# A change to a kernel

A Trainium2 kernel in raw Bass. Each change is traced through the code before it is run; then its result is given, and at the end why.

## The inputs

From the reference program:

~~~python
D_MODEL = 1024
BATCH = 1
SEQ = 512
DEPTH = 1
HEAD_DIM = 128
MIX_WIDTH = D_MODEL
GDN_WIDTH = MIX_WIDTH // 2
RET_WIDTH = MIX_WIDTH - GDN_WIDTH
GDN_HEADS = GDN_WIDTH // HEAD_DIM
RET_HEADS = RET_WIDTH // HEAD_DIM
SHORT_CONV = 4
FFN_CONV = 3
D_FF = ((8 * D_MODEL // 3 + 255) // 256) * 256
CHUNK = 64
RET_ROPE_BASE = 10000.0
EPS = 1e-6
IN_SPLITS = (GDN_WIDTH, GDN_WIDTH, GDN_WIDTH, GDN_WIDTH, GDN_HEADS, GDN_HEADS,
             RET_WIDTH, RET_WIDTH, RET_WIDTH, RET_WIDTH)
IN_COLS = 4 * GDN_WIDTH + 2 * GDN_HEADS + 4 * RET_WIDTH
DEPTH_2 = 2
N_ATTN_HEADS = 8
HEAD_DIM_2 = D_MODEL // 16
ATTN_DIM = N_ATTN_HEADS * HEAD_DIM_2
Q_BLOCK = 128
FORGET_BIAS_MEAN = 3.0
POOL_WINDOWS = (2, 4, 8, 16)
N_POOL_GROUPS = len(POOL_WINDOWS)
POOL_GROUP_DIM = D_MODEL // 8
POOL_DIM = N_POOL_GROUPS * POOL_GROUP_DIM
EVEN_IN_DIM = 3 * ATTN_DIM + N_ATTN_HEADS + POOL_DIM
EVEN_MIX_DIM = ATTN_DIM + POOL_DIM
CONV_DIM = D_MODEL
CONV_WIDTH = 31
D_FF_2 = 2816
def setup_inputs(seed=0):
    out = dict(first_inputs(seed))
    for name, value in second_inputs(seed + 1).items():
        if name != "x":
            out[name + "_2"] = value
    return out
def setup_inputs(seed=0):
    import zlib
    import numpy as np
    out = dict(_drawn_inputs(seed))
    spreads = {}
    factors = {'gdn_norm_w': 5.494,
     'mlp_norm_w': 3.598,
     'even_q_norm_g_2': 5.637,
     'even_k_norm_g_2': 4.501,
     'odd_dw_b_2': 3.266,
     'odd_ln_b_2': 6.625,
     'ffn_conv_b_2': 3.185}
    for name, (base, spread) in spreads.items():
        noise = np.random.default_rng([zlib.crc32(name.encode()), seed]).standard_normal(out[name].shape)
        drawn = base * np.exp(spread * noise) if base else spread * noise
        out[name] = __import__('jax').numpy.asarray(drawn.astype(out[name].dtype))
    for name, factor in factors.items():
        out[name] = (out[name] * factor).astype(out[name].dtype)
    return out
~~~

## The kernel

This version passes the check below. Parts that the changes do not touch are left out, as marked.

~~~python
from collections import namedtuple
from contextlib import ExitStack
import numpy as np
import concourse.bass as bass
from concourse import mybir
F32 = mybir.dt.float32
F32R = mybir.dt.float32r
ALU = mybir.AluOpType
ACT = mybir.ActivationFunctionType
AX = mybir.AxisListType.X
P = 128
S = 512
D = 1024
DK = D // P
TB = S // P
F_FF = 2816
FC = F_FF // P
HEADS = 4
AH, AD = 8, 64
TAPS_GDN, TAPS_FF, TAPS_DW = 4, 3, 31
WINDOWS = (2, 4, 8, 16)
# ... lines 22 to 28 left out
RING = 4
NEG = -3.0e38
LEVELS = 5
Q = 32
NB = P // Q
ROOTS = "natural_log_exp_and_others"
SLOTS = 51
# ... lines 36 to 69 left out
    def give(self, sem):
        self.made[sem] = self.made.get(sem, 0) + 1
        self.newest = sem
        return sem
# ... lines 74 to 86 left out
ARENA = 212800 // 4 - COMMON - 24
SEMS = """cols_ready cols_rest consts_ready mix_ready mask_ready decay_ready even_ready out_stored
# ... lines 89 to 104 left out
def allocate(nc, ctx):
    def sb(name, shape, dt=F32):
        return ctx.enter_context(nc.sbuf_tensor(name, shape, dt))
    consts = sb("consts", [P, SMALL])
    return names(
# ... lines 110 to 113 left out
        eps=sb("eps", [P, 1]),
        bank=[ctx.enter_context(nc.psum_tensor(f"bank{i}", [P, S], F32)) for i in range(8)],
        raw_ready=[ctx.enter_context(nc.semaphore(f"raw_ready{i}")) for i in range(RAWS)],
        packed=[ctx.enter_context(nc.semaphore(f"packed{i}")) for i in range(KEPT)],
        shifted=[ctx.enter_context(nc.semaphore(f"shifted{i}")) for i in range(KEPT)],
        x_ready=[ctx.enter_context(nc.semaphore(f"x_ready{i}")) for i in range(DK)],
        **{s: ctx.enter_context(nc.semaphore(s)) for s in SEMS})
def col(c, name, k=0, parts=P):
    at = COL_AT[name] + k
    return c.cols[0:parts, at:at + 1]
# ... lines 124 to 127 left out
def tensor_program(c, m1, ff, m2, cf, e):
    n = Counts()
    bank = c.bank
    held = {}
    at = dict(piece=0, group=0)
    def mm(out, lhsT, rhs, start, stop):
        return e.matmul(out, lhsT, rhs, start=start, stop=stop, skip_group_check=True)
    def split_product(out, wh, wl, xh, xl, start, stop):
        mm(out, wh, xh, start, False)
        mm(out, wh, xl, False, False)
        return mm(out, wl, xh, False, stop)
    def take(j):
        if j in held:
            e.wait_ge(c.evac, held[j] + 1)
        held[j] = at["group"]
        at["group"] += 1
# ... lines 144 to 147 left out
    def piece(j, xh, xl, ks, first=True, last=True, ready=None, base=0):
        g = at["piece"]
        at["piece"] += 1
        e.wait_ge(c.lo_ready, g + 1)
        for i, k in enumerate(ks):
            if ready is not None:
                e.wait_ge(ready, base + k + 1)
            done = split_product(bank[j][:, :], c.wh[:, g % RING, i * P:(i + 1) * P], c.wl[:, g % RING, i * P:(i + 1) * P],
                                 xh[:, k, :], xl[:, k, :], first and i == 0, last and i == len(ks) - 1)
        done.then_inc(n.give(c.block_done), 1)
    def first_pair():
        at["piece"] += 2
        for j, k in [(0, 0), (0, 1), (1, 0), (1, 1)] + [(j, k) for k in range(2, DK) for j in range(2)]:
            if k == 0:
                e.wait_ge(c.lo_ready, j + 1)
            if j == 0 or k == 0:
                e.wait_ge(c.nl_ready, k + 1)
            done = split_product(bank[j][:, :], c.wh[:, j, k * P:(k + 1) * P], c.wl[:, j, k * P:(k + 1) * P],
                                 c.nh[:, k, :], c.nl[:, k, :], k == 0, k == DK - 1)
            if k == DK - 1:
                done.then_inc(n.give(c.block_done), 1)
    def token_pieces(ready=None, base=0, between=None, fn=None):
        for w in range(RING):
            g = at["piece"]
            at["piece"] += 1
            e.wait_ge(c.lo_ready, g + 1)
            if ready is not None:
                e.wait_ge(ready, base + 2 * w + 2)
            for t in range(TB):
                if w == 0:
                    take(t)
                for k in (2 * w, 2 * w + 1):
                    ts, ws = slice(t * P, (t + 1) * P), slice((k % 2) * S, (k % 2 + 1) * S)
                    done = split_product(bank[t][:, :], c.nh[:, k, ts], c.nl[:, k, ts],
                                         c.wh[:, g % RING, ws], c.wl[:, g % RING, ws], k == 0, k == DK - 1)
            done.then_inc(n.give(c.block_done), 1)
            for i in (between or {}).get(w, ()):
                fn(i)
    def token_sums(i, j=7):
        vacate(j)
        e.wait_ge(c.acc_done, (DK - 1) * (i + 1))
        mm(bank[j][:, :], c.ones[:, :], c.acc[:, :], True, True).then_inc(n.give(c.stat_done), 1)
    def root_columns(j):
        for t in range(TB):
            done = mm(bank[j][:, t:t + 1], c.r[0:8, t * P:(t + 1) * P], c.ident[0:8, 0:1], True, True)
        done.then_inc(n.give(c.rcol_done), 1)
# ... lines 194 to 209 left out
    def down_slices(j, yh, yl, ready=None, base=0):
        take(j)
        piece(j, yh, yl, range(HEADS), ready=ready, base=base)
    take(0)
    take(1)
    first_pair()
    for s in range(2, 2 * HEADS):
        take(s % 4)
        piece(s % 4, c.nh, c.nl, range(DK))
# ... lines 219 to 224 left out
    take(0)
    piece(0, c.nh, c.nl, range(DK))
# ... lines 227 to 229 left out
    def ret_scores(s):
# ... lines 231 to 233 left out
        mm(bank[2 + s % 2][:, 0:S - j * P], m1.rk[:, h, j * P:(j + 1) * P], m1.rq[:, h, j * P:S],
           True, True).then_inc(n.give(c.ret_scored), 1)
    def ret_output(s):
# ... lines 237 to 240 left out
        mm(bank[4 + h % 2][:, j * P:S], m1.rv[:, j, h * P:(h + 1) * P], m1.pt[:, s % 3, 0:S - j * P],
           j == 0, j == TB - 1).then_inc(n.give(c.ret_done), 1)
    def head_sum(i):
# ... lines 244 to 246 left out
        mm(bank[m1.sum_bank[i % 6]][:, :], c.ones[:, :], m1.hsq[i], True, True).then_inc(n.give(c.head_summed), 1)
    for i in range(12):
        j = i % 2 if i else 6
        take(j)
        piece(j, c.nh, c.nl, range(DK))
# ... lines 252 to 261 left out
        if i == 1:
            vacate(6)
            e.wait_ge(c.decay_rows, 1)
            for t in range(TB):
                done = e.transpose(bank[6][:, t * 64:(t + 1) * 64], m1.rows[0:64, t * P:(t + 1) * P], c.ident[0:64, 0:64])
            done.then_inc(n.give(c.gcols_done), 1)
        if i == 2:
            for h in (0, 1):
                if h == 1:
                    e.wait_ge(c.gcols_ready, 1)
                mm(bank[7 - h % 2][:, :], m1.select[0:64, h * P:(h + 1) * P], m1.rows[0:64, :], True, True).then_inc(n.give(c.spread), 1)
        if i == 4:
            for h in (2, 3):
                e.wait_ge(c.spread_used, h - 1)
                mm(bank[7 - h % 2][:, :], m1.select[0:64, h * P:(h + 1) * P], m1.rows[0:64, :], True, True).then_inc(n.give(c.spread), 1)
        if i == 9:
            e.wait_ge(c.spread_used, HEADS)
            for q in range(4):
                head_sum(q)
        if i == 10:
            e.wait_ge(c.ret_copied, HEADS)
            for q in range(4, 6):
                head_sum(q)
        if i == 11:
            for q in range(6, 12):
                head_sum(q)
    hs = [slice(h * P, (h + 1) * P) for h in range(HEADS)]
    def four(j, fn):
        for h in range(HEADS):
            done = fn(h, bank[j][:, hs[h]])
        return done
    def chunk_bank(t, g):
        i = 4 * t + g
# ... lines 295 to 301 stand in the diff
            t, cs = i - 1, slice((i - 1) * P, i * P)
            if t == 0:
                e.wait_ge(c.head_logged, 12)
                e.wait_ge(c.head_scaled, 12)
            four(chunk_bank(t, 0), lambda h, o: e.transpose(o, m1.gk[:, h, cs], c.ident[:, :])).then_inc(n.give(c.chunk_ready), 1)
            four(chunk_bank(t, 1), lambda h, o: mm(o, m1.gk[:, h, cs], m1.gk[:, h, cs], True, True)).then_inc(n.give(c.chunk_ready), 1)
            four(chunk_bank(t, 2), lambda h, o: mm(o, m1.gk[:, h, cs], m1.gq[:, h, cs], True, True)).then_inc(n.give(c.chunk_ready), 1)
# ... lines 309 to 314 stand in the diff
        if lv == 0:
            e.wait_ge(c.mask_ready, 16 * 3)
        else:
            e.wait_ge(c.level_done, 2 * (lv - 1) + pair + 1)
        for t, h, b, at8 in blocks_of(pair):
            rows, w = slice(b * Q, (b + 1) * Q), (t * HEADS + h) * Q
            done = mm(bank[2 + pair][rows, at8 * Q // 2:(at8 + 1) * Q // 2], m1.M[rows, t, h * P + b * Q:h * P + (b + 1) * Q],
                      odd_blocks(m1.U3[rows, w:w + Q], lv), True, True)
        done.then_inc(n.give(c.z_done), 1)
    def grow(lv, pair):
        e.wait_ge(c.z_ready, 2 * lv + pair + 1)
        e.wait_ge(c.T_ready, 2 * (lv - 1) + pair + 1)
        for t, h, b, at8 in blocks_of(pair):
            rows, w, z = slice(b * Q, (b + 1) * Q), (t * HEADS + h) * Q, (t * HEADS + h) * Q // 2
            done = mm(bank[4 + pair][rows, at8 * Q // 2:(at8 + 1) * Q // 2], m1.T3[rows, w:w + Q],
                      m1.Z3[rows, z:z + Q // 2], True, True)
        done.then_inc(n.give(c.grown), 1)
    all16 = [(t, h, slice((t * HEADS + h) * Q, (t * HEADS + h + 1) * Q)) for t in range(TB) for h in range(HEADS)]
    def turn_pairs():
        e.wait_ge(c.level_done, 2 * LEVELS)
        for t, h, w in all16:
            for b in (0, 2):
                done = mm(bank[6][b * Q:(b + 1) * Q, w], m1.M[(b + 1) * Q:(b + 2) * Q, t, h * P + b * Q:h * P + (b + 1) * Q],
                          m1.U3[(b + 1) * Q:(b + 2) * Q, w], True, True)
        done.then_inc(n.give(c.far_done), 1)
    def grow_pairs():
        e.wait_ge(c.T_ready, 2 * LEVELS)
        e.wait_ge(c.far_z, 2)
        for t, h, w in all16:
            for b in (0, 2):
                rows = slice(b * Q, (b + 1) * Q)
                mm(bank[7][rows, w], m1.T3[rows, w], m1.Z5[rows, w], True, True)
            done = mm(bank[7][Q:2 * Q, w], m1.Z5[0:Q, w], m1.T3[0:Q, w], True, True)
        done.then_inc(n.give(c.far_done), 1)
    def turn_halves():
        e.wait_ge(c.far_taken, 9)
        for t in range(TB):
            for h in range(HEADS):
                at8 = (t % 2) * HEADS + h
                done = mm(bank[2 + t // 2][0:2 * Q, at8 * 2 * Q:(at8 + 1) * 2 * Q], m1.M[2 * Q:P, t, h * P:h * P + 2 * Q],
                          m1.U[2 * Q:P, t, h * P + 2 * Q:(h + 1) * P], True, True)
            if t % 2:
                done.then_inc(n.give(c.far_done), 1)
    def grow_halves():
        e.wait_ge(c.far_z, 4)
        for t in range(TB):
            for h in range(HEADS):
                at8, w = (t % 2) * HEADS + h, slice((t * HEADS + h) * 2 * Q, (t * HEADS + h + 1) * 2 * Q)
                done = mm(bank[4 + t // 2][0:2 * Q, at8 * 2 * Q:(at8 + 1) * 2 * Q], m1.T6[:, w], m1.Z6[:, w], True, True)
            if t % 2:
                done.then_inc(n.give(c.far_done), 1)
    e.wait_ge(c.chunk_used, 4 * TB)
    for lv in range(LEVELS):
# ... lines 368 to 388 stand in the diff
            e.wait_ge(c.state_ready, t)
        for h in range(HEADS):
            o = bank[2][:, hs[h]]
            done = mm(o, m1.U[:, t, hs[h]], m1.vb[:, t, hs[h]], True, t == 0)
# ... lines 393 to 399 stand in the diff
        if t >= 2:
            e.wait_ge(c.o_used, t - 1)
        for h in range(HEADS):
            o = bank[4 + t % 2][:, hs[h]]
            if t > 0:
                mm(o, m1.state[t % 2][:, hs[h]], m1.qd[:, h, t * P:(t + 1) * P], True, False)
            done = mm(o, m1.u[:, hs[h]], m1.qk[:, t, hs[h]], t == 0, True)
# ... lines 407 to 416 stand in the diff
    feed_forward(1)
    small = dict(read=None)
    def small_product(lhsT, rhs, done, read, j=7):
        if j == 7:
            e.wait_ge(*small["read"])
            small["read"] = read
        else:
            vacate(j)
        mm(bank[j][:, :], lhsT, rhs, True, True).then_inc(n.give(done), 1)
    def att_sum(i, j=7):
        e.wait_ge(c.att_squared, i + 1)
        small_product(m2.half_ones, m2.hsq[i % 2], c.att_summed, (c.att_logged, i + 1), j)
    def forget(h, j=7):
        e.wait_ge(c.f_rows, 1)
        small_product(m2.select[:, h * P:(h + 1) * P], m2.rows[0:AH, :], c.forget_done, (c.forget_read, h + 1), j)
# ... lines 432 to 434 left out
    def second_sum(w):
        if w == 1:
# ... lines 437 to 439 left out
            mm(bank[6][:, :], c.ones[:, :], m2.accb, True, True).then_inc(n.give(c.stat_done), 1)
# ... lines 441 to 444 left out
    take(4)
    piece(4, c.nh, c.nl, range(DK))
    take(5)
    piece(5, c.nh, c.nl, range(DK))
    take(6)
    piece(6, c.nh, c.nl, range(DK))
    e.wait_ge(c.even_ready, 16 * 4)
    small["read"] = (c.rcol_ready, 2)
    att_sum(0)
    forget(0, 2)
    take(0)
    piece(0, c.nh, c.nl, range(DK))
# ... lines 457 to 459 left out
    def scores(s):
# ... lines 461 to 467 left out
        for q in range(2):
            lo = q * AD
            mm(bank[2 + q][:, 0:(t + 1) * P], m2.q[lo:lo + AD, p, t * P:(t + 1) * P],
               m2.k[lo:lo + AD, p, 0:(t + 1) * P], True, True).then_inc(n.give(c.scores_done), 1)
    def flip(s):
# ... lines 473 to 478 left out
        for q in range(2):
            e.wait_ge(c.weights_ready, 2 * s + q + 1)
            for j in range(t + 1):
                done = e.transpose(bank[4 + q][:, j * P:(j + 1) * P], m2.p[s % 2][q][:, j * P:(j + 1) * P], c.ident[:, :])
            done.then_inc(n.give(c.turned), 1)
    def output(s):
# ... lines 485 to 490 left out
        for j in range(t + 1):
            for q in range(2):
                lo = q * AD
                done = mm(bank[6][lo:lo + AD, t * P:(t + 1) * P], m2.v[:, j, p * P + lo:p * P + lo + AD],
                          m2.pt[s % 2][q][:, j * P:(j + 1) * P], j == 0, j == t)
        done.then_inc(n.give(c.att_done), 1)
    def fill(i, j):
        take(j)
        if FILL[i][0] == "out":
            piece(j, m2.yph, m2.ypl, range(HEADS), ready=c.pool_low if FILL[i][1] == 0 else None)
# ... lines 501 to 523 left out
    def taps(ch):
# ... lines 525 to 531 left out
        for m in range(PACKED):
# ... lines 533 to 537 left out
            for j in range(4):
                at_w = (4 * m + j) * 32
                done = mm(bank[4 + q][32 * j:32 * j + 32, :], cf.packed[:, i, at_w:at_w + 32], cf.shifted[:, i, j, 4 * m:4 * m + S],
                          m == 0, m == PACKED - 1)
        done.then_inc(n.give(c.taps_done), 1)
    for ch in range(DK):
# ... lines 544 to 553 left out
        if ch == LAG + 1:
            e.wait_ge(c.taps_used, 1)
            mm(bank[6][:, :], c.ones[:, :], cf.u[:, 0, :], True, True).then_inc(n.give(c.pivot_done), 1)
# ... lines 557 to 560 left out
    mm(bank[6][:, :], c.ones[:, :], cf.u[:, DK - 1, :], False, True).then_inc(n.give(c.ln_done), 1)
    e.wait_ge(c.u_square, DK)
    mm(bank[7][:, :], c.ones[:, :], c.sq[:, (DK - 1) % 2, :], False, True).then_inc(n.give(c.ln_done), 1)
# ... lines 564 to 567 left out
    e.wait_ge(c.lo_ready, g + 3)
    for k in range(DK):
        for step, (w, x, ready) in enumerate(((c.wh, cf.yh, c.ln_hi), (c.wl, cf.yh, c.ln_hi), (c.wh, cf.yl, c.ln_low))):
            e.wait_ge(ready, k + 1)
            for j in range(3):
                done = mm(bank[j][:, :], w[:, (g + j) % RING, k * P:(k + 1) * P], x[:, k, :],
                          k == 0 and step == 0, k == DK - 1 and step == 2)
                if k == DK - 1 and step == 2:
                    done.then_inc(n.give(c.block_done), 1)
# ... lines 577 to 581 left out
def scalar_program(c, m1, ff, m2, cf, e):
    n = Counts()
    bank = c.bank
    at = dict(feed=0, group=0)
    def act(out, in_, func, sem, **kw):
        return e.activation(out, in_, func, **kw).then_inc(n.give(sem), 1)
    def settle():
        sem, count = n.latest()
        e.wait_ge(sem, count)
    def feed():
        s = at["feed"]
        at["feed"] += 1
        if s >= NPIECES:
            return
        w = PIECES[s][2]
        e.wait_ge(c.raw_ready[s % RAWS], 16 * (s // RAWS + 1))
        if s >= RING:
            e.wait_ge(c.block_done, s - RING + 1)
        act(c.wh[:, s % RING, 0:w], c.raw[:, s % RAWS, 0:w], ACT.Copy, c.hi_ready)
    def group(k=1):
        at["group"] += k
        e.wait_ge(c.evac, at["group"])
# ... lines 604 to 635 left out
    def feed_forward(i, conv, bias):
# ... lines 637 to 639 left out
        for b in range(blocks + 2):
            if b < blocks:
# ... lines 642 to 652 left out
                act(ff.conv[:, b % 4, :], ff.pad[:, b % 3, TAPS_FF - 1:], ACT.Identity if bias else ACT.Copy, c.tap_done,
                    scale=col(c, conv, b * TAPS_FF + TAPS_FF - 1), **kw)
# ... lines 655 to 672 left out
    for k in range(DK):
        if k >= 3:
            e.wait_ge(c.acc_done, k - 2)
        act(c.acc[:, :] if k == 0 else c.sq[:, k % 2, :], c.res[:, k, :], ACT.Square, c.sq_ready)
# ... lines 677 to 681 left out
    for s in range(2, 9):
        feed()
        if s == 2:
            e.wait_ge(c.cols_rest, 16)
            act(m1.ea[0:HEADS, :], col(c, "a_log", parts=HEADS), ACT.Exp, c.ea_ready)
# ... lines 687 to 689 left out
    for w in range(RING):
        feed()
    e.wait_ge(c.gates_for_act, 1)
    act(m1.ln[0:64, :], m1.az[0:64, :], ACT.Exp, c.act_step, scale=-1.0)
    settle()
    act(m1.ln[0:64, :], m1.ln[0:64, :], ACT.Ln, c.gates_logged, bias=1.0)
    at["group"] = 13
# ... lines 697 to 700 left out
    def square_heads(src, first):
        for q in range(4):
            act(m1.hsq[first + q], src[:, q, :], ACT.Square, c.head_squared)
    def roots_of(first, count, scale):
        e.wait_ge(c.head_summed, first + count)
        head_root(lambda q: bank[m1.sum_bank[(first + q) % 6]][:, :], lambda q: m1.hsq[first + q], c.head_logged, c.head_root,
                  count, scale)
    for i in range(12):
        feed()
        group()
        act(m1.g[i // HEADS][:, i % HEADS, :], m1.pad[:, i % 3, TAPS_GDN - 1:TAPS_GDN - 1 + S], ACT.Copy, c.gdn_tap,
            scale=col(c, "gdn_conv", i * TAPS_GDN + TAPS_GDN - 1))
# ... lines 713 to 719 left out
        if i in (4, 6):
            first = 0 if i == 4 else 2
            e.wait_ge(c.dec_ready, 2 if i == 4 else HEADS + 1)
            for t in range(TB):
                for h in (first, first + 1):
                    act(m1.M[:, t, h * P:(h + 1) * P], m1.M[:, t, h * P:(h + 1) * P], ACT.Exp, c.act_step, scale=-1.0,
                        bias=m1.gcols[:, t, 32 + h:33 + h])
            pair = m1.qk[:, :, first * P:(first + 2) * P]
            act(pair, pair, ACT.Exp, c.act_step)
        if i == 6:
            act(m1.kds[:, :, :], m1.kds[:, :, :], ACT.Exp, c.act_step)
            act(m1.kbgs[:, :, :], m1.kbgs[:, :, :], ACT.Exp, c.act_step)
            act(m1.beta[:, :, :], m1.gcols[:, :, 32:32 + HEADS], ACT.Exp, c.decayed)
        if 1 <= i <= 9:
            silu(i - 1)
        if i in (3, 5):
            for h in ((0, 1) if i == 3 else (2, 3)):
                e.wait_ge(c.spread_taken, h + 1)
                act(m1.qd[:, h, :], bank[7 - h % 2][:, :], ACT.Exp, c.spread_used)
# ... lines 739 to 744 left out
        if i == 10:
            square_heads(m1.gq, 8)
            roots_of(0, 4, 1.0)
        if i == 11:
            roots_of(4, 2, 1.0 / P)
    roots_of(6, 2, 1.0 / P)
    roots_of(8, 4, 1.0)
    feed()
    for q in (9, 10, 11):
        silu(q)
    def ret_high(i):
        e.wait_ge(c.ret_mix, i + 1)
        act(m1.yrh[:, i, :], c.sq[:, i % 2, :], ACT.Copy, c.ret_hi)
    def gate_silu(i):
        group()
        if i < HEADS:
# ... lines 761 to 767 stand in the diff
        if 1 <= i <= HEADS:
            ret_high(i - 1)
# ... lines 770 to 776 stand in the diff
        act(U16[rows, :, rows], small[rows], ACT.Copy, c.far_taken)
    e.wait_ge(c.far_done, 1)
    rows = slice(2 * Q, 3 * Q)
    act(m1.Z5[rows, :], bank[6][rows, :], ACT.Copy, c.far_z)
    for b in (0, 1):
        rows = slice(b * Q, (b + 1) * Q)
        act(U16[rows, :, rows], small[rows], ACT.Copy, c.far_taken)
    e.wait_ge(c.T_ready, 2 * LEVELS)
    for b in (0, 1):
        rows = slice(b * Q, (b + 1) * Q)
        act(T6[rows, :, rows], m1.T3[rows, :].rearrange("p (a n) -> p a n", n=Q), ACT.Copy, c.far_taken)
    e.wait_ge(c.far_done, 2)
# ... lines 789 to 794 stand in the diff
        scale=-1.0)
    feed()
    at["group"] += 8
# ... lines 798 to 829 stand in the diff
        if i >= 2:
            e.wait_ge(c.att_scaled, i - 1)
        act(m2.hsq[i % 2], (m2.q if i % 2 else m2.k)[:, i // 2, :], ACT.Square, c.att_squared)
    def att_root(i, j=7):
        e.wait_ge(c.att_summed, i + 1)
        act(m2.hsq[i % 2], bank[j][:, :], ACT.Ln, c.att_logged, bias=c.eps[:, 0:1], scale=1.0 / AD)
        settle()
        act(m2.hsq[i % 2], m2.hsq[i % 2], ACT.Exp, c.att_root, scale=-0.5)
    def forget(h, j=7):
        e.wait_ge(c.forget_done, h + 1)
        if h >= 4:
            e.wait_ge(c.scored, 2 * TB * (h // 2 - 1))
        act(m2.nrow[:, h % 4, :], bank[j][:, :], ACT.Copy, c.forget_row, scale=-1.0)
    def pool_high(g):
        e.wait_ge(c.pooled, g + 1)
        act(m2.yph[:, g, :], bank[7][:, :], ACT.Copy, c.pool_hi, scale=col(c, "pool_scale", g))
    for w in range(RING):
        feed()
        if w == 1:
            e.wait_ge(c.stat_done, n.due(c.stat_done))
            act(m2.r1, bank[7][:, :], ACT.Ln, c.act_step, bias=c.eps[:, 0:1], scale=1.0 / D)
            settle()
            act(m2.q1, m2.r1, ACT.Exp, c.act_step, scale=-1.0)
            act(m2.r1, m2.r1, ACT.Exp, c.root_done, scale=-0.5)
            e.wait_ge(c.stat_done, n.due(c.stat_done))
            e.wait_ge(c.second_sum, 1)
            act(m2.q1, m2.q1, ACT.Ln, c.act_step, bias=c.eps[:, 0:1], scale=1.0 / D)
            settle()
            act(m2.q1, m2.q1, ACT.Exp, c.root_done, scale=-0.5)
# ... lines 859 to 862 left out
    act(m2.ln[0:AH, :], m2.az[0:AH, :], ACT.Exp, c.act_step, scale=-1.0)
    settle()
    act(m2.ln[0:AH, :], m2.ln[0:AH, :], ACT.Ln, c.f_logged, bias=1.0)
    at["group"] += TB + 1
# ... lines 867 to 876 left out
    def softmax(s):
        w = (s % TB + 1) * P
        for q in range(2):
            e.wait_ge(c.scored, 2 * s + q + 1)
            act(m2.p[s % 2][q][:, 0:w], m2.s[q][:, 0:w], ACT.Exp, c.powers, scale=-1.0, bias=m2.nmax[:, q:q + 1],
# ... lines 882 to 939 left out
    act(cf.rstd, cf.rstd, ACT.Ln, c.act_step, bias=c.eps[:, 0:1])
    settle()
    act(cf.rstd, cf.rstd, ACT.Exp, c.rstd_ready, scale=-0.5)
# ... lines 943 to 957 left out
def vector_program(c, m1, ff, m2, cf, e):
    n = Counts()
    bank = c.bank
    at = dict(feed=0, piece=0)
    def tt(out, a, b, op, sem):
        return e.tensor_tensor(out, a, b, op).then_inc(n.give(sem), 1)
# ... lines 964 to 967 left out
    def stt(out, a, s, b, op0, op1, sem):
        return e.scalar_tensor_tensor(out=out, in0=a, scalar=s, in1=b, op0=op0, op1=op1).then_inc(n.give(sem), 1)
    def clear(t, sem=None, value=0.0):
        e.memset(t, value).then_inc(n.give(sem or c.vec_step), 1)
    def settle():
        sem, count = n.latest()
        e.wait_ge(sem, count)
    def feed():
        s = at["feed"]
        at["feed"] += 1
        if s >= NPIECES:
            return
        w = PIECES[s][2]
        e.wait_ge(c.hi_ready, s + 1)
        tt(c.wl[:, s % RING, 0:w], c.raw[:, s % RAWS, 0:w], c.wh[:, s % RING, 0:w].bitcast(F32), ALU.subtract, c.lo_ready)
    def arrive(pieces=1):
        at["piece"] += pieces
        e.wait_ge(c.block_done, at["piece"])
# ... lines 986 to 1000 left out
    def add_block(j, k):
        tt(c.res[:, k, :], bank[j][:, :], c.res[:, k, :], ALU.add, c.evac)
# ... lines 1003 to 1061 left out
    def rope(s):
# ... lines 1063 to 1065 left out
        e.stream_shuffle(m1.ropes[2 + s % 2], x, [i ^ 1 for i in range(32)]).then_inc(n.give(c.vec_step), 1)
# ... lines 1067 to 1140 left out
    for i in range(12):
        arrive()
# ... lines 1143 to 1146 left out
        if i == 0:
            e.wait_ge(c.gates_logged, 1)
            e.wait_ge(c.ea_ready, 1)
            a, b = slice(0, HEADS), slice(32, 32 + HEADS)
            ts(m1.az[a, :], m1.z[a, :], 0.0, ALU.max, c.vec_step)
            ts(m1.az[b, :], m1.z[b, :], 0.0, ALU.min, c.vec_step)
            settle()
            tt(m1.az[a, :], m1.az[a, :], m1.ln[a, :], ALU.add, c.vec_step)
            tt(m1.rows[b, :], m1.az[b, :], m1.ln[b, :], ALU.subtract, c.vec_step)
            settle()
            ts(m1.az[a, :], m1.az[a, :], m1.ea[a, :], ALU.mult, c.vec_step, -1.0, ALU.mult)
            settle()
            for t in range(TB):
                cs = slice(t * P, (t + 1) * P)
                e.tensor_tensor_scan(m1.rows[a, cs], c.ones[a, :], m1.az[a, cs], 0.0, ALU.mult, ALU.add).then_inc(
                    n.give(c.decay_rows if t == TB - 1 else c.vec_step), 1)
# ... lines 1163 to 1178 left out
        if i == 7:
            e.wait_ge(c.decayed, 1)
            ts(m1.cd[:, :, :], m1.qd[:, :, :].rearrange("p h (t s) -> p t h s", s=P)[:, :, :, P - 1], 1.0, ALU.mult, c.vec_step)
# ... lines 1182 to 1189 left out
    def chunk(t):
# ... lines 1191 to 1194 left out
        tt(heads_view(m1.kbg[:, t, :]), b, over_tokens(m1.kbgs[:, t, :]), ALU.mult, c.vec_step)
# ... lines 1196 to 1199 left out
    def ret_low(h):
        e.wait_ge(c.ret_hi, h + 1)
        tt(m1.yrl[:, h, :], c.sq[:, h % 2, :], m1.yrh[:, h, :].bitcast(F32), ALU.subtract, c.ret_low)
    def gate_block(i):
        arrive()
        if i < HEADS:
            scaled(c.sq[:, i % 2, :], i % 2)
        else:
            scaled(m1.gg[:, i - HEADS, :], i % 2)
    for i in range(TB + 1):
        if i in (2, 3):
            ret_low(i - 2)
            settle()
        gate_block(i)
        if i == 0:
            for q in range(4, 12):
                head_scale(q)
            settle()
        feed()
        if i:
            e.wait_ge(c.rg_silu, i)
            if i == 1:
                e.wait_ge(c.head_scaled, 12)
# ... lines 1223 to 1233 stand in the diff
        e.wait_ge(c.z_done, 2 * lv + pair + 1)
        w = Q // 2
        tt(m1.Z3[:, columns(pair, w)].rearrange("p (a w) -> p a w", w=w),
           bank[2 + pair][:, 0:2 * HEADS * w].rearrange("p (a w) -> p a w", w=w),
           m1.levels[:, lv * w:(lv + 1) * w].unsqueeze(1).to_broadcast([P, 2 * HEADS, w]), ALU.mult, c.z_ready)
    def take_grown(lv, pair):
        if lv:
            e.wait_ge(c.grown, 2 * (lv - 1) + pair + 1)
            z = bank[4 + pair][:, 0:HEADS * Q]
        else:
            settle()
            z = m1.Z3[:, columns(pair, Q // 2)]
        u = odd_blocks(m1.U3[:, columns(pair, Q)], lv)
        tt(u, u, z.rearrange("p (b w) -> p b w", w=1 << lv), ALU.subtract, c.level_done)
    def flip(pair):
        settle()
# ... lines 1250 to 1262 stand in the diff
        take_grown(lv, 0)
        flip(0)
        if lv == 0:
# ... lines 1266 to 1290 stand in the diff
        e.wait_ge(c.o_hi, t + 1)
        cs = slice(t * P, (t + 1) * P)
        tt(m1.ygl[:, :, cs], heads_view(m1.o[t % 2]), m1.ygh[:, :, cs].bitcast(F32), ALU.subtract, c.gdn_low)
    for t in range(TB):
# ... lines 1295 to 1303 stand in the diff
                ts(m1.state[1], bank[3][:, :], 1.0, ALU.mult, c.state_ready)
            else:
                settle()
                tt(m1.state[(t + 1) % 2], m1.state[(t + 1) % 2], bank[3][:, :], ALU.add, c.state_ready)
            settle()
        if t >= 1:
            if t == 1:
                e.wait_ge(c.gg_silu, HEADS)
# ... lines 1312 to 1329 stand in the diff
        feed()
        chunk_low(1, k)
        if k == 0:
            tt(c.wfe[:, :], c.cols[:, COL_AT["final_norm"]:COL_AT["final_norm"] + DK],
               c.cols[:, COL_AT["even_norm"]:COL_AT["even_norm"] + DK], ALU.mult, c.wfe_ready)
    feed_forward(1, "mlp_conv")
    for g in range(2):
        clear(m2.pool[:, g, 0:16])
    def rest(chunks):
        for k in chunks:
            stt(c.res[:, k, :], c.res[:, k, :], col(c, "final_norm", k), m2.r1, ALU.mult, ALU.mult, c.vec_step)
    def att_scale(i):
        e.wait_ge(c.att_root, i + 1)
        x = (m2.q if i % 2 else m2.k)[:, i // 2, :]
        stt(x, x, m2.qs[:, 0:1] if i % 2 else col(c, "k_norm"), m2.hsq[i % 2], ALU.mult, ALU.mult, c.att_scaled)
    def forget(h, j=7):
        e.wait_ge(c.forget_row, h + 1)
        stt(heads_view(m2.ndiag[:, h % 4, :]), heads_view(bank[j][:, :]), -1.0,
            m2.causal.unsqueeze(1).to_broadcast([P, TB, P]), ALU.mult, ALU.add, c.forget_read)
    def pool(g):
        x, width, window = m2.pool[:, g % 2, :], 1, WINDOWS[g]
        while width < window:
            y = m2.win[:, 0 if width in (1, 4) else 1, :]
            settle()
            tt(y[:, 2 * width - 1:], x[:, 2 * width - 1:], x[:, width - 1:16 + S - width], ALU.add, c.vec_step)
# ... lines 1355 to 1359 left out
        stt(m2.mixed, x[:, 16:], 1.0 / window, u, ALU.mult, ALU.subtract, c.vec_step)
        settle()
        tt(m2.mixed[:, 0:16], x[:, 16:32], m2.count[:, g * 16:(g + 1) * 16], ALU.mult, c.vec_step)
        settle()
        tt(m2.mixed[:, 0:16], m2.mixed[:, 0:16], u[:, 0:16], ALU.subtract, c.mixed_ready)
    def pool_low(g):
        e.wait_ge(c.pool_hi, g + 1)
        stt(m2.ypl[:, g, :], bank[7][:, :], col(c, "pool_scale", g), m2.yph[:, g, :].bitcast(F32),
            ALU.mult, ALU.subtract, c.pool_low)
    def even_block(name, k, j):
        arrive()
        if name == "out":
            add_block(j, k)
        else:
            scaled(dict(k=m2.k, q=m2.q)[name][:, k, :] if name != "u" else m2.pool[:, k % 2, 16:], j)
    for w in range(RING):
        arrive()
# ... lines 1377 to 1390 left out
    ts(m2.qs[:, :], col(c, "q_norm"), float(AD) ** -0.5, ALU.mult, c.vec_step)
    clear(m2.unit[0:AH, :], value=1.0)
    arrive()
    tt(z, bank[4][0:AH, :], c.r[0:AH, :], ALU.mult, c.evac)
    settle()
    ts(z, z, col(c, "b_f", parts=AH), ALU.add, c.vec_step)
    settle()
    ts(az, z, -1.0, ALU.mult, c.vec_step)
# ... lines 1399 to 1402 left out
    ts(z, z, 0.0, ALU.min, c.vec_step)
    settle()
    tt(z, z, ln, ALU.subtract, c.vec_step)
# ... lines 1406 to 1434 left out
    def normed(s):
        w = (s % TB + 1) * P
        for q in range(2):
            e.wait_ge(c.powers, 2 * s + q + 1)
            e.reciprocal(m2.rsum[:, q:q + 1], m2.sum[:, q:q + 1]).then_inc(n.give(c.vec_step), 1)
# ... lines 1440 to 1571 left out
def sync_program(c, m1, m2, cf, d, out, e):
# ... lines 1573 to 1575 left out
    def raw(s):
        name, i, w = PIECES[s]
        if s >= RAWS:
            e.wait_ge(c.lo_ready, s - RAWS + 1)
# ... lines 1580 to 1604 left out
    for s in range(3, NPIECES):
# ... lines 1606 to 1615 left out
        if s == even + 9:
            e.wait_ge(c.block_done, even + 3)
# ... lines 1618 to 1629 left out
def build(nc, d, out):
    with ExitStack() as ctx:
        c = allocate(nc, ctx)
        def arena(stack, phase, base, **spec):
            with ExitStack() as skip:
                if base:
                    skip.enter_context(nc.sbuf_tensor(f"{phase}_before", [P, base], F32))
                return {name: skip.enter_context(nc.sbuf_tensor(f"{phase}_{name}", shape, dt))
                        for name, (shape, dt) in spec.items()}
        def slots(A, first, count=None):
            if count is None:
                return A[:, first * S:(first + 1) * S]
            return A[:, first * S:(first + count) * S].rearrange("p (k s) -> p k s", s=S)
        A = arena(ctx, "mixer1", 0, arena=([P, ARENA], F32))["arena"]
        small, at = {}, SLOTS * S
        for name, shape in dict(gcols=(TB, 64), kds=(TB, HEADS), kbgs=(TB, HEADS), beta=(TB, HEADS), cd=(TB, HEADS)).items():
            w = shape[0] * shape[1]
            small[name] = A[:, at:at + w].rearrange("p (a b) -> p a b", b=shape[1])
            at += w
        small["ea"] = A[:, at:at + 1]
        low = slots(A, 35)
        m1 = names(
            rq=slots(A, 0, 4), rk=slots(A, 4, 4), rv=slots(A, 8, 4), decay=slots(A, 12, 4), pt=slots(A, 16, 3),
            decay_all=A[:, 12 * S:16 * S], ropes=[slots(A, 19 + i) for i in range(4)],
            g=[slots(A, 23, 4), slots(A, 27, 4), slots(A, 31, 4)], gk=slots(A, 23, 4), gq=slots(A, 27, 4), gv=slots(A, 31, 4),
            pad=A[:, 35 * S:35 * S + 3 * (TAPS_GDN - 1 + S)].rearrange("p (k s) -> p k s", s=TAPS_GDN - 1 + S),
            masks=A[:, 39 * S - 2 * P:39 * S], above=A[:, 39 * S - 2 * P:39 * S - P], below=A[:, 39 * S - P:39 * S],
            qd=slots(A, 39, 4), M=slots(A, 43, 4), qk=slots(A, 47, 4),
            tables=A[:, 43 * S:45 * S], cos=slots(A, 43), sin=slots(A, 44), z=slots(A, 45), az=slots(A, 46), ln=slots(A, 47),
            select=slots(A, 42),
            rows=slots(A, 22), d=c.sq[:, 0, :].rearrange("p (t s) -> p t s", s=P),
# ... lines 1661 to 1671 stand in the diff
        B = arena(ctx, "even", 0, arena=([P, ARENA], F32))["arena"]
        small, at = {}, 49 * S
        for name, w in dict(causal=P, sums=P + len(WINDOWS) * 16, qs=1, nmax=2, sum=2, rsum=2, part=2).items():
            small[name] = B[:, at:at + w]
            at += w
        assert at <= 50 * S
        def with_past(first):
            return B[:, first * S:first * S + 2 * (16 + S)].rearrange("p (k s) -> p k s", s=16 + S)
        m2 = names(
            q=slots(B, 0, 4), k=slots(B, 4, 4), v=slots(B, 8, 4), nrow=slots(B, 12, 4), ndiag=slots(B, 16, 4),
            hsq=[slots(B, 20), slots(B, 21)], q1=slots(B, 22), s=[slots(B, 22), slots(B, 23)],
            z=slots(B, 24), az=slots(B, 25), ln=slots(B, 26), unit=slots(B, 27),
            p=[[slots(B, 24), slots(B, 25)], [slots(B, 26), slots(B, 27)]], r1=slots(B, 28),
            pt=[[c.sq[:, 0, :], c.sq[:, 1, :]], [c.acc[:, :], slots(B, 28)]],
            select=B[0:AH, 29 * S:31 * S], rows=slots(B, 31), pool=with_past(33), win=with_past(37), mixed=slots(B, 48),
            wpool=B[:, 50 * S:51 * S].rearrange("p (k s) -> p k s", s=P), accb=ff.accb,
            half_ones=small["sums"][:, 0:P], count=small["sums"][:, P:], **small,
            **arena(ctx, "att", 32 * S, yah=([P, HEADS, S], F32R), yal=([P, HEADS, S], F32R)),
            **arena(ctx, "pool", 40 * S, yph=([P, HEADS, S], F32R), ypl=([P, HEADS, S], F32R)))
        K = TAPS_DW - 1 + S
        one = ([P, S], F32)
        own = arena(ctx, "conf", 0, shifted=([P, KEPT, 4, SHIFTED], F32), packed=([P, KEPT, PACKED * P], F32), val=([P, 2, S], F32),
# ... lines 1694 to 1698 left out
        cf = names(t=[own["ring"][:, i, :] for i in range(3)], **own,
                   **arena(ctx, "ln", 0, yh=([P, DK, S], F32R), yl=([P, DK, S], F32R)))
        block = ctx.enter_context(nc.Block())
        @block.tensor
        def _(e):
            tensor_program(c, m1, ff, m2, cf, e)
        @block.scalar
        def _(e):
            scalar_program(c, m1, ff, m2, cf, e)
        @block.vector
        def _(e):
            vector_program(c, m1, ff, m2, cf, e)
        @block.sync
        def _(e):
            sync_program(c, m1, m2, cf, d, out, e)
def shape_constants():
    i = np.arange(P)
    out = dict(consts=np.concatenate([np.ones((P, P)), np.eye(P)], 1))
# ... lines 1717 to 1721 left out
    count = np.concatenate([np.repeat((1.0 / np.minimum(t + 1, w))[None], P, 0) for w in WINDOWS], 1)
    out["even_sums"] = np.concatenate([(i[:, None] // AD == i[None, :] // AD) * 1.0, count], 1)
    r = np.arange(Q)
    levels = []
    for lv in range(LEVELS):
        a, b = r[None, :] >> lv, r[:, None] >> lv
        levels.append((((a >> 1) == (b >> 1)) * (a == b + 1) * 1.0)[:, (r >> lv) % 2 == 1])
# ... lines 1729 to 1737 left out
def lay_out(a):
# ... lines 1739 to 1744 left out
    def narrow(parts):
        w = np.zeros((D, P), np.float32)
        for at, v in parts:
            w[:, at:at + v.shape[1]] = v
# ... lines 1749 to 1760 left out
    gq, gk, gv, gg = (w[:, i * g:(i + 1) * g] for i in range(4))
# ... lines 1762 to 1821 left out
~~~

## The check

Each version is built for the chip and then run in the instruction-level simulator with its race detector on. The run must end, and the outputs must be finite and agree with the reference within bounds. A version can fail by a data race, a semaphore race, a deadlock, NaN or inf, wrong values, a read of memory that it has not written, or a refusal by the build. The simulator fills memory that was never written with NaN and refuses most reads of bytes that still belong to an earlier tile.

## Change 1, to the kernel above

~~~diff
--- before.py
+++ after.py
@@ -295,7 +295,7 @@
         if i >= 6:
             e.wait_ge(c.chunk_used, i - 5)
         return 2 + i % 6
-    for i in range(8):
+    for i in range(6):
         take(i % 2)
         piece(i % 2, c.nh, c.nl, range(DK))
         if 1 <= i <= TB:
@@ -309,6 +309,23 @@
             if t == 0:
                 e.wait_ge(c.gdn_silu, 12)
             four(chunk_bank(t, 3), lambda h, o: e.transpose(o, m1.gv[:, h, cs], c.ident[:, :])).then_inc(n.give(c.chunk_ready), 1)
+    first = at["piece"]
+    parts = iter([(i % 2, first + i - 6, k, DK, c.nh, c.nl) for i in (6, 7) for k in range(DK)] +
+                 [(m % 2, first + 2 + m, k, HEADS, m1.yrh, m1.yrl) for m in range(DK) for k in range(HEADS)])
+    def weights(count):
+        for _ in range(count):
+            j, g, k, ks, xh, xl = next(parts)
+            if k == 0:
+                take(j)
+                e.wait_ge(c.lo_ready, g + 1)
+                at["piece"] = g + 1
+            if g == first + 2:
+                e.wait_ge(c.ret_low, k + 1)
+            ws = slice(k * P, (k + 1) * P)
+            done = split_product(bank[j][:, :], c.wh[:, g % RING, ws], c.wl[:, g % RING, ws], xh[:, k, :], xl[:, k, :],
+                                 k == 0, k == ks - 1)
+            if k == ks - 1:
+                done.then_inc(n.give(c.block_done), 1)
     def blocks_of(pair):
         return [(t, h, b, (t % 2) * HEADS + h) for t in (2 * pair, 2 * pair + 1) for h in range(HEADS) for b in range(NB)]
     def turn(lv, pair):
@@ -368,21 +385,27 @@
         turn(lv, 0)
         turn(lv, 1)
         if lv:
+            weights(1)
             grow(lv, 0)
             grow(lv, 1)
+        weights(2)
     turn_pairs()
+    weights(2)
     grow_pairs()
+    weights(2)
     turn_halves()
+    weights(2)
     grow_halves()
-    down_slices(0, m1.yrh, m1.yrl, c.ret_low, 0)
+    weights(2)
     e.wait_ge(c.far_taken, 11)
     for t in range(1, TB):
         four(1 + t, lambda h, o: mm(o, m1.kbg[:, t, hs[h]], m1.U[:, t, hs[h]], True, True)).then_inc(n.give(c.nw_done), 1)
+    weights(2)
     def chunk_sum(t):
         e.wait_ge(c.o_squared, t + 1)
-        if t >= 1:
+        if 1 <= t < TB - 1:
             e.wait_ge(c.o_logged, t)
-        mm(bank[7][:, :], c.ones[:, :], m1.osq, True, True).then_inc(n.give(c.o_summed), 1)
+        mm(bank[6 if t == TB - 1 else 7][:, :], c.ones[:, :], m1.osq[t // (TB - 1)], True, True).then_inc(n.give(c.o_summed), 1)
     e.wait_ge(c.nw_ready, TB - 1)
     for t in range(TB):
         if t > 0:
@@ -393,7 +416,7 @@
             if t > 0:
                 done = mm(o, m1.nw[t][:, hs[h]], m1.state[t % 2][:, hs[h]], False, True)
         done.then_inc(n.give(c.u_done), 1)
-        down_slices(t % 2, m1.yrh, m1.yrl)
+        weights(2)
         e.wait_ge(c.u_ready, t + 1)
         if t < TB - 1:
             four(3, lambda h, o: mm(o, m1.kd[:, t, hs[h]], m1.u[:, hs[h]], True, True)).then_inc(n.give(c.ds_done), 1)
@@ -407,10 +430,8 @@
         done.then_inc(n.give(c.o_done), 1)
         if t >= 1:
             chunk_sum(t - 1)
-    down_slices(0, m1.yrh, m1.yrl)
     chunk_sum(TB - 1)
-    down_slices(1, m1.yrh, m1.yrl)
-    down_slices(0, m1.yrh, m1.yrl)
+    weights((DK - 4) * HEADS)
     e.wait_ge(c.gdn_low, TB)
     for m in range(DK):
         down_slices(m % 2, m1.ygh, m1.ygl)
@@ -761,7 +782,7 @@
             act(c.sq[:, i % 2, :], c.sq[:, i % 2, :], ACT.Silu, c.rg_silu)
         else:
             act(m1.gg[:, i - HEADS, :], m1.gg[:, i - HEADS, :], ACT.Silu, c.gg_silu)
-    for i in range(TB + 4):
+    for i in range(TB + 3):
         if i:
             feed()
         gate_silu(i)
@@ -770,7 +791,7 @@
     U16 = m1.U.rearrange("p t (h n) -> p (t h) n", n=P)
     T6 = m1.T6.rearrange("p (a n) -> p a n", n=2 * Q)
     small = m1.U3.rearrange("p (a n) -> p a n", n=Q)
-    e.wait_ge(c.cleared, 2)
+    e.wait_ge(c.cleared, 1 + TB)
     e.wait_ge(c.level_done, 2 * LEVELS)
     for b in (2, 3):
         rows = slice(b * Q, (b + 1) * Q)
@@ -789,6 +810,8 @@
     act(U16[0:Q, :, Q:2 * Q], bank[7][0:Q, :].rearrange("p (a n) -> p a n", n=Q), ACT.Copy, c.far_taken, scale=-1.0)
     e.wait_ge(c.far_done, 4)
     act(m1.Z6[:, S:2 * S], bank[3][0:2 * Q, :], ACT.Copy, c.far_z)
+    feed()
+    gate_silu(TB + 3)
     e.preload_act_table_set(ROOTS)
     e.wait_ge(c.far_done, 6)
     act(U16[0:2 * Q, 2 * HEADS:, 2 * Q:P], bank[5][0:2 * Q, :].rearrange("p (a n) -> p a n", n=2 * Q), ACT.Copy, c.far_taken,
@@ -798,32 +821,40 @@
     for t in range(1, TB):
         e.wait_ge(c.nw_done, t)
         act(m1.nw[t], bank[1 + t][:, :], ACT.Copy, c.nw_ready, scale=-1.0)
+    feed()
+    def o_square(t):
+        e.wait_ge(c.o_done, t + 1)
+        act(m1.osq[t // (TB - 1)], bank[4 + t % 2][:, :], ACT.Square, c.o_squared)
     def o_root(t):
         e.wait_ge(c.o_summed, t + 1)
-        if t >= 1:
+        if 1 <= t < TB - 1:
             e.wait_ge(c.o_used, t)
-        act(m1.ort, bank[7][:, :], ACT.Ln, c.o_logged, bias=c.eps[:, 0:1], scale=1.0 / P)
-        settle()
-        act(m1.ort, m1.ort, ACT.Exp, c.o_rooted, scale=-0.5)
+        ort = m1.ort[t // (TB - 1)]
+        act(ort, bank[6 if t == TB - 1 else 7][:, :], ACT.Ln, c.o_logged, bias=c.eps[:, 0:1], scale=1.0 / P)
+        settle()
+        act(ort, ort, ACT.Exp, c.o_rooted, scale=-0.5)
     def o_high(t):
         e.wait_ge(c.o_mix, t + 1)
         act(m1.ygh[:, :, t * P:(t + 1) * P], heads_view(m1.o[t % 2]), ACT.Copy, c.o_hi)
     for t in range(TB):
         e.wait_ge(c.u_done, t + 1)
         act(m1.u, bank[2][:, :], ACT.Copy, c.u_ready)
-        feed()
+        if t == 1:
+            feed()
+        if t == TB - 1:
+            o_square(t)
         if t >= 1:
             o_root(t - 1)
-        e.wait_ge(c.o_done, t + 1)
-        act(m1.osq, bank[4 + t % 2][:, :], ACT.Square, c.o_squared)
+        if t < TB - 1:
+            o_square(t)
         if t >= 2:
             o_high(t - 2)
-    feed()
     o_root(TB - 1)
     o_high(TB - 2)
     feed()
     o_high(TB - 1)
-    feed()
+    for m in range(4, DK):
+        feed()
     residual(1, 1)
     feed_forward(1, "mlp_conv", None)
     def att_square(i):
@@ -1223,11 +1254,6 @@
             tt(c.sq[:, (i - 1) % 2, :], c.sq[:, (i - 1) % 2, :], m1.oret[:, i - 1, :], ALU.mult, c.ret_mix)
             chunk(i - 1)
     ret_low(2)
-    for h in range(HEADS):
-        tt(m1.qd[:, h, :], m1.qd[:, h, :], m1.gq[:, h, :], ALU.mult, c.vec_step)
-    settle()
-    clear(m1.U, c.cleared)
-    clear(m1.T6, c.cleared)
     def columns(pair, w):
         return slice(pair * 2 * HEADS * w, (pair + 1) * 2 * HEADS * w)
     def mask_turned(lv, pair):
@@ -1250,13 +1276,16 @@
         e.transpose(m1.T3[:, columns(pair, Q)], m1.U3[:, columns(pair, Q)]).then_inc(n.give(c.T_ready), 1)
     U16 = m1.U.rearrange("p t (h n) -> p (t h) n", n=P)
     T6 = m1.T6.rearrange("p (a n) -> p a n", n=2 * Q)
-    for i in range(TB + 1, TB + 4):
-        gate_block(i)
-        feed()
-    ret_low(3)
+    def out_block(m):
+        arrive()
+        add_block(m % 2, m)
+        feed()
     for lv in range(LEVELS):
         if lv == 0:
+            gate_block(TB + 1)
             e.wait_ge(c.mask_ready, 16 * 3)
+        if lv == 3:
+            gate_block(TB + 2)
         mask_turned(lv, 0)
         if lv:
             mask_turned(lv, 1)
@@ -1266,25 +1295,35 @@
             mask_turned(lv, 1)
         take_grown(lv, 1)
         flip(1)
+        if lv == 0:
+            clear(m1.T6, c.cleared)
+        else:
+            tt(m1.qd[:, lv - 1, :], m1.qd[:, lv - 1, :], m1.gq[:, lv - 1, :], ALU.mult, c.vec_step)
+            clear(m1.U[:, lv - 1, :], c.cleared)
+        if lv in (0, 3):
+            feed()
     e.wait_ge(c.far_done, 1)
+    settle()
     ts(m1.Z5[0:Q, :], bank[6][0:Q, :], 1.0, ALU.mult, c.far_z)
+    ret_low(3)
     e.wait_ge(c.far_done, 2)
     rows = slice(2 * Q, 3 * Q)
     ts(U16[rows, :, 3 * Q:P], bank[7][rows, :].rearrange("p (a n) -> p a n", n=Q), -1.0, ALU.mult, c.far_taken)
     rows = slice(Q, 2 * Q)
     ts(T6[rows, :, 0:Q], bank[7][rows, :].rearrange("p (a n) -> p a n", n=Q), -1.0, ALU.mult, c.far_taken)
+    gate_block(TB + 3)
     e.wait_ge(c.far_done, 3)
     ts(m1.Z6[:, 0:S], bank[2][0:2 * Q, :], 1.0, ALU.mult, c.far_z)
+    feed()
+    out_block(0)
     e.wait_ge(c.far_done, 5)
     ts(U16[0:2 * Q, 0:2 * HEADS, 2 * Q:P], bank[4][0:2 * Q, :].rearrange("p (a n) -> p a n", n=2 * Q), -1.0, ALU.mult, c.far_taken)
-    arrive()
-    add_block(0, 0)
-    feed()
+    out_block(1)
     def o_mix(t):
         e.wait_ge(c.o_rooted, t + 1)
         if t >= 2:
             e.wait_ge(c.gdn_low, t - 1)
-        stt(m1.o[t % 2], bank[4 + t % 2][:, :], col(c, "gdn_norm"), m1.ort, ALU.mult, ALU.mult, c.o_used)
+        stt(m1.o[t % 2], bank[4 + t % 2][:, :], col(c, "gdn_norm"), m1.ort[t // (TB - 1)], ALU.mult, ALU.mult, c.o_used)
         settle()
         tt(heads_view(m1.o[t % 2]), heads_view(m1.o[t % 2]), m1.gg[:, :, t * P:(t + 1) * P], ALU.mult, c.o_mix)
     def o_low(t):
@@ -1295,9 +1334,8 @@
         if t > 0 and t < TB - 1:
             e.wait_ge(c.o_done, t)
             tt(heads_view(m1.state[(t + 1) % 2]), heads_view(m1.state[t % 2]), over_tokens(m1.cd[:, t, :]), ALU.mult, c.vec_step)
-        arrive()
-        add_block(t % 2, 1 + t)
-        feed()
+        if t % 2:
+            out_block(2 + t // 2)
         if t < TB - 1:
             e.wait_ge(c.ds_done, t + 1)
             if t == 0:
@@ -1312,18 +1350,12 @@
             o_mix(t - 1)
         if t >= 2:
             o_low(t - 2)
+    o_low(TB - 2)
     o_mix(TB - 1)
-    o_low(TB - 2)
-    arrive()
-    add_block(0, 5)
-    feed()
-    arrive()
-    add_block(1, 6)
-    feed()
+    out_block(4)
     o_low(TB - 1)
-    arrive()
-    add_block(0, 7)
-    feed()
+    for m in range(5, DK):
+        out_block(m)
     for k in range(DK):
         arrive()
         add_block(k % 2, k)
@@ -1661,11 +1693,11 @@
             hsq=[slots(A, i) for i in (19, 20, 21, 22, 16, 17, 4, 5, 12, 13, 14, 15)], sum_bank=(6, 7, 2, 3, 4, 5),
             oret=slots(A, 0, 4), kbg=slots(A, 4, 4), kd=slots(A, 8, 4), vb=slots(A, 12, 4), gg=slots(A, 0, 4),
             levels=A[:, 16 * S:16 * S + LEVELS * Q // 2], Z3=A[:, 16 * S + P:16 * S + P + S // 2], T3=slots(A, 17), U3=slots(A, 22),
-            Z5=slots(A, 31), Z6=A[0:2 * Q, 32 * S:34 * S], T6=A[0:2 * Q, 23 * S:25 * S], U=slots(A, 27, 4),
-            nw=[None, slots(A, 34), slots(A, 22), slots(A, 31)], state=[slots(A, 16), slots(A, 17)], u=slots(A, 7),
-            o=[slots(A, 5), slots(A, 6)], ort=slots(A, 4), osq=c.sq[:, 0, :], **small,
+            Z5=slots(A, 27), Z6=A[0:2 * Q, 25 * S:27 * S], T6=A[0:2 * Q, 23 * S:25 * S], U=slots(A, 31, 4),
+            nw=[None, slots(A, 22), slots(A, 23), slots(A, 24)], state=[slots(A, 16), slots(A, 17)], u=slots(A, 7),
+            o=[slots(A, 5), slots(A, 6)], ort=[slots(A, 4), slots(A, 8)], osq=[c.sq[:, 0, :], c.sq[:, 1, :]], **small,
             **arena(ctx, "ret_low", 18 * S, yrl=([P, HEADS, S], F32R)), **arena(ctx, "ret_high", 35 * S, yrh=([P, HEADS, S], F32R)),
-            **arena(ctx, "gdn_low", 23 * S, ygl=([P, HEADS, S], F32R)), **arena(ctx, "gdn_high", 43 * S, ygh=([P, HEADS, S], F32R)))
+            **arena(ctx, "gdn_low", 27 * S, ygl=([P, HEADS, S], F32R)), **arena(ctx, "gdn_high", 43 * S, ygh=([P, HEADS, S], F32R)))
         own = arena(ctx, "ff", 0, yh=([P, FC, S], F32R), yl=([P, FC, S], F32R), pad=([P, 3, TAPS_FF - 1 + S], F32),
                     conv=([P, 4, S], F32))
         ff = names(sqb=[own["conv"][:, 0, :], own["conv"][:, 1, :]], accb=own["conv"][:, 2, :], **own)
~~~

### Trace

1. The hunks, in order:
 - PE gate loop: 8 to 6 pieces. A new `weights` iterator covers gate pieces 6 and 7 and the eight `yrh/yrl` pieces on banks 0/1.
 - PE levels: `weights(1)` or `weights(2)` is placed between the turn/grow steps and replaces `down_slices`.
 - `chunk_sum`: the last one uses bank 6 and `osq[1]`.
 - ACT: gate loop of 7, `cleared` wait 1+TB, gate 7 after Z6, feeds redistributed, `o_square(3)` before `o_root(2)`, `ort` doubled.
 - DVE: `out_block`; gates 5 to 7 spread over the levels; `qd` products and clears inside the levels; `out_block` at odd t.
 - Layout: Z5 to slot 27, Z6 to 25-26, U to 31-34, nw to 22-24, ort[1] to 8, osq[1] to `c.sq[:,1]`, ygl to 27-30.

2. Does the iterator run out or fall short? It holds 2·8 + 8·4 = 48 items. Level 0 takes 2 and levels 1-4 take 3 each, giving 14. The calls after turn_pairs, grow_pairs, turn_halves, grow_halves and nw bring it to 24. The t loop takes 8 (32), and `weights((DK - 4) * HEADS)` takes 16 (48). The count is exact.

3. When do the pieces finish on PE? Gate 6 ends with item 7 at the end of level 2. Gate 7 ends with item 15 after turn_pairs. m=0 ends with item 19 after turn_halves, and m=1 with item 23 after nw. m=2 ends at t=1 and m=3 at t=3. DVE's `gate_block(TB + 2)` at lv 3 waits for an already issued piece, and `gate_block(TB + 3)` follows far_done 2, also behind gate 7. `take(0)` for m=0 needs gate 6's evac, which DVE performs at lv 3. These close.

4. Is `yrl` ready? `if g == first + 2: e.wait_ge(c.ret_low, k + 1)` needs 4 at item 19, before grow_halves. DVE issues `ret_low(3)` right after its Z5 copy, and turn_halves has already been issued by PE. The wait closes.

5. Memory moves. U over gv (31-34): the transposes of gv are consumed through `chunk_ready`/`chunk_used`; the exact waits in `chunk` are left out. Z5 over gq[0]: the `qd` product reads gq[0] at lv 1. ACT's write to Z5 follows `cleared` 5, whose last increment comes after all four products on the same DVE queue, and DVE itself calls `settle()` first. nw[1] over U3 and nw[2..3] over T6: ACT writes them after far_done 6 and `nw_done`, and PE reaches nw only after `far_taken` 11. These close on the printed waits.

6. The doubled buffers. `ort[1]` is slot 8, which is kd[:,0]. kd is last read by PE at t=2, and `o_root(3)` waits for o_summed 4, a later PE increment. `osq[1]` is sq[1], last read by `ret_low(3)`, which PE awaited. Bank 6 was last read by the two Z5 copies, awaited with `far_z` 2. Dropping the `o_logged` and `o_used` waits at t=3 is covered by the second copies.

7. Feed totals over this region. ACT formerly did 7+1+4+3 = 15, and now does 6+1+1+1+1+1+4 = 15. DVE formerly did 8+1+4+3 = 16, and now does 5+2+1+2+2+1+3 = 16. ACT has one earlier `feed()` before `for q in (9, 10, 11)`, standing for gate 0, since its gate loop has `if i:`. So ACT has 16 slots to DVE's 16. The opening feeds that fix the absolute index on both engines are partly left out; slot-for-slot pairing is the reading the printed loops support.

8. Pair the slots. DVE feed 8 (after Z6) pairs with ACT's feed before `gate_silu(TB + 3)`, and DVE 9 (`out_block(0)`) with ACT's feed after the bank-5 copy. DVE 10 (`out_block(1)`) pairs with ACT's feed after the nw copies, and DVE 11 (`out_block(2)`, t=1) with ACT's `if t == 1`. DVE 12 (`out_block(3)`, t=3) pairs with ACT's next feed, which is now the one between `o_high(TB - 2)` and `o_high(TB - 1)`.

9. Can ACT get to that twelfth feed? After its t loop ACT runs `o_root(TB - 1)`, which passes: PE issues chunk_sum(3) after o_squared 4. Then comes `o_high(TB - 2)`, which is `e.wait_ge(c.o_mix, 3)`. The third increment of `o_mix` is in DVE's `o_mix(2)`.

10. Where is DVE? At t=3 the body first does `if t % 2: out_block(2 + t // 2)`, that is `out_block(3)`: arrive (m=3 done by PE at t=3), add_block, then `feed()` with `e.wait_ge(c.hi_ready, s + 1)`. Only later in the same trip does `o_mix(t - 1)` = `o_mix(2)` come. DVE therefore waits for ACT's twelfth feed, while ACT waits for `o_mix` 3 behind DVE's wait. The Trainium skill's overview says each engine has its own instruction stream and engines meet only through semaphores, and its PSUM page that the ScalarE and VectorE queues are strict FIFO, so neither side can pass its wait.

11. Did the earlier version have this cycle? There ACT's `feed()` sat in every trip of the t loop, before `o_root(t - 1)`. DVE's thirteenth feed at t=3 paired with ACT's thirteenth (1+7+1+4) inside t=3, ahead of any `o_high(2)`. The reduction to `if t == 1` removed that early feed for t=3.

12. Could `hi_ready` already be there? It would be if ACT ran at least one more piece ahead of DVE before this region, which only left-out lines could show. The early return `if s >= NPIECES` does not apply, since the gdn pieces and the feed-forward follow. If DVE were instead ahead in index, the wait would be for a still later ACT feed, and the cycle would remain.

13. At the other DVE feeds, t=1 works: ACT's feed there needs block m=2, issued by PE before its `u_ready` wait. `out_block(4)` comes after `o_mix(3)`, so it would be free if reached.

14. Forecast: memory reuse looks ordered and item counts are exact, but at t=3 DVE's `feed()` inside `out_block(3)` and ACT's `o_high(2)` are expected to wait on each other, stopping the run. The remaining doubt is the hidden offset of the feed indices.

Verdict before the run: it deadlocks (chance of passing: 30 in 100).

### Result

The version deadlocked.

~~~text
DeadlockException: Deadlock detected!
simulate(): machine quiescent with 7 timeline(s) still parked — deadlock:
  Core 0: ACT waits for DVE, DVE waits for ACT.
  Core 0: ACT is stuck at I-9620 (Activation, kernel.py:608): o_mix (Sem205) is 2 and must be >= 3. DVE I-12231 (TensorTensor, kernel.py:994) would add 1, but comes 3 instructions after I-12226, where DVE is stuck; 1 more instruction would add to it.
  Core 0: DVE is stuck at I-12226 (TensorTensor, kernel.py:994): hi_ready (Sem127) is 40 and must be >= 41. ACT I-9623 (Activation, kernel.py:608) would add 1, but comes 2 instructions after I-9620, where ACT is stuck; 269 more instructions would add to it.
  Core 0: PL is stuck at I-15956 (EventSemaphore): barrier_Pool_Activation_PE_DVE_SP_gather (Sem96) is 0 and must be >= 4. ACT I-15947 (Drain, just after kernel.py:608) would add 1, but comes 1210 instructions after I-9620, where ACT is stuck; 3 more instructions would add to it.
  Core 0: PE is stuck at I-2022 (EventSemaphore, just before kernel.py:134): evac (Sem130) is 37 and must be >= 38. DVE I-12242 (TensorTensor, kernel.py:994) would add 1, but comes 9 instructions after I-12226, where DVE is stuck; 224 more instructions would add to it.
  Core 0: SP is stuck at I-15240 (DMACopy, kernel.py:1607): lo_ready (Sem128) is 40 and must be >= 41. DVE I-12226 (TensorTensor, kernel.py:994) would add 1, but DVE is stuck at it; 269 more instructions would add to it.
~~~

## Trying a fix

Step 10 found this fault: `hi_ready` stays at 40 of 41 for DVE in `out_block(3)`, while ACT needs `o_mix` 3 and has 2. The repair puts that ACT `feed()` ahead of `o_high(TB - 2)`; t == 3 matches DVE's odd trips.

~~~diff
--- before.py
+++ after.py
@@ -840,5 +840,5 @@
         e.wait_ge(c.u_done, t + 1)
         act(m1.u, bank[2][:, :], ACT.Copy, c.u_ready)
-        if t == 1:
+        if t % 2:
             feed()
         if t == TB - 1:
@@ -852,5 +852,4 @@
     o_root(TB - 1)
     o_high(TB - 2)
-    feed()
     o_high(TB - 1)
     for m in range(4, DK):
~~~

The feed moved to t == 3 needs `block_done` 37, which is piece m=3; PE issues it after `u_done` 4 and before its wait for `u_ready` 4, so ACT passes. ACT still has six feeds for `out_block(2)` to `out_block(7)`, and the next follows `o_high(3)`, whose `o_mix` 4 DVE gives before `out_block(4)`. The remaining risk is a race in the moved slots that the deadlock hid, since some waits are left out. Chance of passing: 85 in 100.

The patched version passed the check.

The run confirms the pairing: ACT's feed at t=3 now precedes `o_high(2)`, and no race showed in the moved slots. The patched version was not run on a chip. The patch cures the fault and keeps the change. ACT's `o_square(3)` and `o_root(2)` now stand behind the feed. Its wait for block m=3 adds no order to them, since `o_done` 4 and `o_summed` 3, which they need anyway, come from matmuls that PE issues after m=3; the feed's `raw_ready` wait is what they newly stand behind.

## Why change 1 failed

The deciding rule comes from the code and the message: each wait sits ahead of the other's increment on its own queue. The skill pages give separate instruction streams and strict FIFO queues for ScalarE and VectorE, so a chip would hang too (not run). Before the change, a feed in every trip of ACT's t loop kept the pairing.

The trace in hindsight. The forecast before the run was right, and steps 8 to 10 decided it.

Recounted: 48 items, 15 to 15 ACT feeds, 16 to 16 DVE feeds, and 1+7+1+4 = 13 all hold.

One phrase is false. Step 1 says "gates 5 to 7 spread over the levels", but only gates 5 and 6 stand in levels 0 and 3; `gate_block(TB + 3)` comes after the levels, following `far_done` 2, as step 3 says. Step 4's clause that `turn_halves` has already been issued holds for PE at item 19, but not for the moment when DVE issues `ret_low(3)`: `turn_halves` waits for `far_taken` 9, and two of those nine increments are DVE's, behind `ret_low(3)`. The wait still closes, because `ret_low(3)` needs nothing from `turn_halves`.

Steps 7, 12 and 14 rested on left-out opening feeds; the first result settles that offset, and the pass of the patched version agrees with it. Step 5's waits in `chunk` are left out of the print.

To carry over. When a change moves or thins out per-trip work that two engines must do in matching order, pair the n-th call on one engine with the n-th on the other, and check that no wait at or ahead of the call that gives the increment needs, directly or through another engine, one issued behind the call that waits for it.
